# A change to a kernel

A Trainium2 kernel in raw Bass. Each change is traced through the code before it is run; then its result is given, and at the end why.

## The inputs

From the reference program:

~~~python
D_MODEL = 1024
BATCH = 1
SEQ = 256
DEPTH = 2
CTX_LEN = 256
GRID_W = 64
CONV_DIM = 512
CONV_K = 31
NA_HEADS = 8
HEAD_DIM = 64
NA_DIM = NA_HEADS * HEAD_DIM
NA_KH_MAX = 8
NA_KW = 16
ROPE_THETA = 10000.0
FFN_DIM = 2816
FFN_CONV_K = 3
N_BRANCH = 2
EPS = 1e-6
GLU_END = 2 * CONV_DIM
QKV_END = GLU_END + 3 * NA_DIM
IN_DIM = QKV_END + N_BRANCH * D_MODEL
N_META = 16
A_HEAD_DIM = 64
A_W = D_MODEL // 2
A_HEADS = A_W // A_HEAD_DIM
IDX_HEADS = 8
IDX_DIM = 64
TOPK_MAX = 256
B_HEAD_DIM = 64
B_HALF = B_HEAD_DIM // 2
B_W = D_MODEL // 4
B_HEADS = B_W // B_HEAD_DIM
C_HEAD_DIM = 64
C_W = D_MODEL // 4
C_HEADS = C_W // C_HEAD_DIM
RET_CHUNK = 128
ROPE_BASE = 10000.0
REL_BUCKETS = 32
REL_MAX_DIST = 128
D_FF = 4 * D_MODEL
Q_BLOCK = 128
IN_SIZES = (A_W, A_W, A_W, IDX_HEADS * IDX_DIM, IDX_DIM, IDX_HEADS, B_W, B_W, B_W, C_W, C_W, C_W, C_W)
IN_COLS = sum(IN_SIZES)
_first_inputs = second_inputs
_narrow_inputs = second_inputs
_drawn_inputs = setup_inputs
def setup_inputs(seed=0):
    out = dict(first_inputs(seed))
    for name, value in second_inputs(seed + 1).items():
        if name != "x":
            out[name + "_2"] = value
    return out
def setup_inputs(seed=0):
    import zlib
    import numpy as np
    out = dict(_drawn_inputs(seed))
    spreads = {}
    factors = {'na_rpb': 4.416, 'diff_lambda_2': 3.727}
    for name, (base, spread) in spreads.items():
        noise = np.random.default_rng([zlib.crc32(name.encode()), seed]).standard_normal(out[name].shape)
        drawn = base * np.exp(spread * noise) if base else spread * noise
        out[name] = jnp.asarray(drawn.astype(out[name].dtype))
    for name, factor in factors.items():
        out[name] = (out[name] * factor).astype(out[name].dtype)
    return out
~~~

## The kernel

This version passes the check below. Parts that the changes do not touch are left out, as marked.

~~~python
import math
from contextlib import ExitStack
import concourse.bass as bass
import numpy as np
from concourse import mybir
F32 = mybir.dt.float32
F32R = mybir.dt.float32r
ALU = mybir.AluOpType
ACT = mybir.ActivationFunctionType
AXX = mybir.AxisListType.X
P = 128
D = 1024
DC = D // P
SEQ = 256
CTX = 256
DEPTH = 2
# ... lines 17 to 19 left out
GRID_W = 64
CONV_C = 512 // P
# ... lines 22 to 24 left out
HD = 64
QC = HEADS * HD // P
FF_C = 2816 // P
RPB_PAD = 128
T_BOTH = SEQ + CTX
META = 16
T2 = SEQ + META
TOPK = 64
A_HEADS = 8
IDX_HEADS = 8
B_HEADS = 4
C_HEADS = 4
FF2_C = 4 * D // P
# ... lines 38 to 45 left out
ADA_RING = 8
# ... lines 47 to 68 left out
TAB = {}
# ... lines 70 to 74 left out
    TAB[_name] = (_n, _n + _w)
# ... lines 76 to 79 left out
def build(nc, A, out, marks):
# ... lines 81 to 83 left out
    seen = {}
    sems = {}
    counts = {}
    ctx = ExitStack()
    def sem(name):
        if name not in sems:
            sems[name] = ctx.enter_context(nc.semaphore(name))
            counts[name] = 0
        return sems[name]
    def done(name, key, by=1):
        s = sem(GROUP.get(name, name))
        counts[GROUP.get(name, name)] += by
        assert (name, key) not in seen, (name, key)
        seen[name, key] = counts[GROUP.get(name, name)]
        return s, by
    def again(name, n):
        counts[name] += n
    def after(name, key, plus=0):
        return sem(SAME.get(name, name)), marks.get((name, key), 1) + plus
    with ctx:
        top = [16512]
        def at(name, shape, dt, offset):
            t = nc.alloc_sbuf_tensor_at(name, [P, *shape], dt, offset=offset)
            return t[(slice(None),) * (len(shape) + 1)]
# ... lines 108 to 113 left out
        bank = [ctx.enter_context(nc.psum_tensor(f"bank{i}", [P, 512], F32)) for i in range(8)]
# ... lines 115 to 124 left out
        mod = sb("mod", [DEPTH, 6 * DC, 2])
        a1 = sb("a1", [DEPTH, DC, 2])
        a2 = sb("a2", [DEPTH, DC, 2])
# ... lines 128 to 134 stand in the diff
        top[0] += 12288
        rinv = at("rinv", [512], F32, work + 10240)
        p_x = at("p_x", [2, 512], F32, work)
        p_c = at("p_c", [2, 256], F32, work + 4096)
        pt_x = at("pt_x", [4, 256], F32, work + 6144)
        pt_c = at("pt_c", [2, 256], F32, work + 10240)
        up_a = at("up_a", [2, 512], F32, work)
# ... lines 142 to 149 stand in the diff
        pt1 = at("pt1", [2, 384], F32, work + 7360)
        relu2 = at("relu2", [2, N1 + N2], F32, work + 5184)
        x_at = top[0]
        X = sb("X", [DC, T_BOTH])
# ... lines 154 to 161 left out
        ffa = at("ffa", [FF_C, T_BOTH], F32, g_at)
# ... lines 163 to 167 left out
        V = sb("V", [4, 512])
# ... lines 169 to 180 left out
        u_hi = at("u_hi", [DC, T2], F32R, o)
        u_lo = at("u_lo", [DC, T2], F32R, o + DC * T2 * 4)
        H = at("H", [DC, T2], F32, o + 2 * DC * T2 * 4)
        decay0 = at("decay0", [4, T2], F32, o + 3 * DC * T2 * 4)
        assert 3 * DC * T2 * 4 + 4 * T2 * 4 <= 2 * DC * T_BOTH * 4
        tab2 = at("tab2", [2 * T2 + N1 + N2 + 4 * 384], F32, x_at)
        cos2, sin2, causal = tab2[:, 0:T2], tab2[:, T2:2 * T2], tab2[:, 2 * T2:2 * T2 + N1 + N2]
        decay1 = tab2[:, 2 * T2 + N1 + N2:].rearrange("p (h n) -> p h n", h=4)
# ... lines 189 to 195 left out
        ff2a = at("ff2a", [FF2_C, T2], F32, o)
# ... lines 197 to 203 left out
        wi_w = at("wi_w", [2, DC, 8], F32R, o)
        wi_r = at("wi_r", [DC, 8], F32, o + 512)
# ... lines 206 to 213 left out
        wis, lam = small[:, 32:48], small[:, 96:104]
# ... lines 215 to 218 left out
        by_offset = nc.dram_tensor("rpb_by_offset", (DEPTH, HEADS, 7, GRID_W, RPB_PAD), F32).ap()
        def par(layer, name, c=None, plus=0):
# ... lines 221 to 224 left out
        def par2(layer, name, c):
            return prm2[:, layer, PRM2[name][0] + c:PRM2[name][0] + c + 1]
        first = {}
        n = 0
        for kind, size in (("l1", L1_SLABS), ("l2", L2_SLABS)):
# ... lines 230 to 233 left out
        def streams(ap, layer, lo=0, hi=SEQ):
# ... lines 235 to 238 left out
        def parts(layer):
            return [(s, slice(s * SEQ, (s + 1) * SEQ)) for s in range(2 if layer == 0 else 1)]
        UNITS = [("a", h, 0) for h in range(A_HEADS)] + [("c", h, 0) for h in range(C_HEADS)]
        UNITS += [("b", h, c) for h in range(B_HEADS) for c in range(2)]
        N_UNITS = len(UNITS)
        def unit_steps(t, slab=None):
# ... lines 245 to 265 left out
        for st in L2_PLAN:
# ... lines 267 to 326 left out
            for q in range(reps * 8, N_SLABS):
                rest(q)
# ... lines 329 to 335 stand in the diff
                act.wait_ge(a, n + (0 if it is None else it * (8 // RING) * 16))
                if q >= RING:
                    act.wait_ge(sem("slab_used"), q - RING + 1 + (0 if it is None else it * 8))
                act.activation(w_hi[:, s, :], raw[:, s, :], ACT.Copy).then_inc(sem("w_hi_ready"), 1)
            def ahead(i):
                while nxt[0] <= min(i + RING - 1, N_SLABS - 1):
                    round_weights(nxt[0])
                    nxt[0] += 1
            def copy(dst, src, **kw):
                return act.activation(dst, src, ACT.Copy, **kw)
            tb = A["tables"]
# ... lines 347 to 356 left out
            for layer in range(DEPTH):
                for h in range(HEADS):
                    off = ((layer * HEADS + h) * 15 + 4) * RPB_PAD
                    src = bass.AP(A["rpb"].tensor, off, [[RPB_PAD, 7], [0, GRID_W], [1, RPB_PAD]])
# ... lines 361 to 368 left out
            def load_bias(layer, h):
                for t in range(2):
                    for r in range(2):
                        off = ((layer * HEADS + h) * 7 + 3 - (2 * t + r)) * GRID_W * RPB_PAD + GRID_W - 1
                        src = bass.AP(by_offset.tensor, off, [[RPB_PAD - 1, GRID_W], [GRID_W * RPB_PAD, 4], [1, GRID_W]])
                        act.dma_start(biash[r * GRID_W:(r + 1) * GRID_W, h % 2, t, :]
                                      .rearrange("p (a b) -> p a b", a=4), src)\
# ... lines 376 to 385 stand in the diff
                        act.wait_ge(*after("norm_summed" if summed else "norm_added", (tag, c - 2)))
                    dst = rinv[:, 0:T] if not summed and c == 0 else sq[:, c % 2, 0:T]
                    act.activation(dst, X_[:, c, 0:T], ACT.Square).then_inc(*done("norm_sq", (tag, c)))
                act.wait_ge(*after("norm_summed", (tag, DC - 1)))
                root(rinv[:, 0:T], aux[0][:, 0:T], "norm_root", tag)
            def norm_round(tag, hi, shift, streams_):
                for c in range(DC):
                    act.wait_ge(*after("normed", (tag, c)))
                    for st, cols in streams_:
# ... lines 395 to 398 left out
                        i.then_inc(*(done("norm_hi", (tag, c)) if st == streams_[-1][0] else done("norm_hi_part", (tag, c, st))))
            def network1(layer):
                T = n_tok(layer)
                first_slab = first["l1", layer]
                def shift(row):
                    return lambda c, st: mod[:, layer, row + c, st:st + 1]
# ... lines 405 to 411 stand in the diff
                ahead(first_slab)
                if layer == 0:
# ... lines 414 to 501 left out
                for c in range(CONV_C):
# ... lines 503 to 505 left out
                    copy(cv_hi[:, c, 0:T], sq[:, c % 2, 0:T]).then_inc(*done("conv_hi", (layer, c)))
                for m in range(DC):
                    ahead(s)
# ... lines 509 to 517 stand in the diff
                    for w, buf in enumerate((up_a, up_g)):
                        if it is None:
                            ahead(s + 2 * j + w)
                        else:
                            round_weights(nxt[0] + 2 * b + w, it)
                        act.wait_ge(sem("slab_used"), s + 2 * j + w + 1 + plus * 2)
                        if j >= 2 or it is not None:
                            act.wait_ge(sem("up_out"), base_up + j - 1 + plus)
                        cc = w * FF_C + j
                        wcol, bcol = par(layer, "fdw", 2 * FF_C + cc, plus), par(layer, "fdwb", cc, plus)
                        ps = lin[(2 * b + w) % 4]
                        act.activation(buf[:, b % 2, 0:T], ps[:, 0:T], ACT.Identity, bias=bcol, scale=wcol)\
                            .then_inc(*done("up_mid", (layer, j, w)))
                    act.wait_ge(sem("up_conv"), 2 * (base_up + j + 1) + plus * 2)
# ... lines 532 to 555 stand in the diff
                        act.dma_start(lamp[:, :], A["lam"][0:1, :].to_broadcast((P, P))).then_inc(*done("lam_in", 0, 16))
                        act.dma_start(decay0[0:16, :, :], tb[0:16, TAB["decay0"][0]:TAB["decay0"][1]]
                                      .rearrange("p (h n) -> p h n", h=4)).then_inc(*done("tab2_in", 0, 16))
                        nh = A_HEADS + B_HEADS
                        for r, (lo, n, off) in enumerate(((S1, N1, T2 - 1 - META), (S2, N2, T2 - 1 - META - P), (S0, N0, T2 - 1))):
                            act.dma_start(bias2[:, :, lo:lo + n],
                                          bass.AP(by_distance.tensor, off, [[VLEN - 1, P], [P * VLEN, nh], [1, n]]))\
# ... lines 563 to 572 stand in the diff
                    for b in range(8):
                        down(5 + b, b, it)
                nxt[0] = dn_first + 16
                again("down_hi", 8)
                down(FF_C - 1, 0)
            def network2(layer):
# ... lines 579 to 603 stand in the diff
                        c = k
                        ahead(s + L2_AT[step])
                        act.wait_ge(*after("chunk", (layer, "p2", c)))
                        ps = lin[l2_bank(step)][:, 0:T2]
                        if c >= GC:
                            act.activation(nt[:, c % 2, 0:T2], ps, ACT.Tanh, scale=0.5).then_inc(*done("p2_out", (layer, c)))
# ... lines 610 to 660 left out
                for c in range(4):
# ... lines 662 to 670 stand in the diff
                    if it is None:
                        ahead(s + j)
                    else:
                        round_weights(nxt[0] + b, it)
                    act.wait_ge(sem("slab_used"), s + j + 1 + plus)
                    if it is not None or j >= 2:
# ... lines 677 to 684 stand in the diff
                        ff1(8 + b, b, it)
# ... lines 686 to 704 stand in the diff
                with act.Fori(0, reps) as it:
                    for b in range(8):
                        ff2(7 + b, b, it)
                nxt[0] = f2 + reps * 8
                again("ff2_hi", 8 * (reps - 1))
                for j in range(7 + reps * 8, FF2_C):
                    ff2(j, j)
            for layer in range(DEPTH):
# ... lines 713 to 719 stand in the diff
            def claim(b):
                if b in readers:
                    pe.wait_ge(*after(*readers.pop(b)))
            def weights(i, it=None):
                pe.wait_ge(sem("w_lo_ready"), i + 1 + (0 if it is None else it * 8))
# ... lines 725 to 730 left out
            def chunk(i, b, T, a_hi, a_lo, key, reader, h_key=None):
                weights(i)
                claim(b)
                for k in range(DC):
                    if h_key:
                        pe.wait_ge(*after("norm_lo", (h_key, k)))
                    mm = three(bank[b][:, 0:T], i, k, a_hi[:, k, 0:T], a_lo[:, k, 0:T], k == 0, k == DC - 1)
# ... lines 738 to 740 left out
            def norm_sum(tag, T, summed=True):
                claim(4)
                if not summed:
                    pe.wait_ge(*after("norm_added", (tag, DC - 1)))
                    pe.matmul(aux[0][:, 0:T], ones_d, rinv[:, 0:T], start=True, stop=True)\
                        .then_inc(*done("norm_summed", (tag, DC - 1)))
                for c in range(DC if summed else 0):
                    pe.wait_ge(*after("norm_sq", (tag, c)))
                    pe.matmul(aux[0][:, 0:T], ones_d, sq[:, c % 2, 0:T], start=c == 0, stop=c == DC - 1)\
                        .then_inc(*done("norm_summed", (tag, c)))
                readers[4] = ("norm_root", tag)
            def ada_turn(u):
                pe.wait_ge(*after("ada_part_out", u))
                for j in range(4):
                    mm = pe.matmul(aux[2 + u % 2][:, 2 * j:2 * j + 2], ada_part[:, u % 2, j * P:(j + 1) * P], sel,
# ... lines 756 to 758 left out
            def ada(u):
                claim(6 + u % 2)
                for q in range(4):
                    a = 4 * u + q
                    pe.wait_ge(*ada_landed(a))
                    for j in range(2):
                        k = 2 * q + j
                        g = 32 * (k % 4)
                        mm = pe.matmul(aux[2 + u % 2][g:g + 32, :], cs[:, k, :], ada_raw[:, a % ADA_RING, j * 512:(j + 1) * 512],
                                       start=k < 4, stop=k >= 4, tile_position=(0, g))
                    mm.then_inc(*done("ada_slab_read", a))
                if u and u != ADA_FIRST:
                    ada_turn(u - 1)
                if u == ADA_FIRST - 1:
# ... lines 773 to 779 stand in the diff
                def ada_here(i):
# ... lines 781 to 862 left out
                def up(j, b, it=None):
                    plus = 0 if it is None else it * 4
                    for w in range(2):
                        i = s + 2 * j + w
                        weights(i, it)
                        bk = (2 * b + w) % 4
                        if it is None:
                            claim(bk)
                        else:
                            pe.wait_ge(sem("up_conv"), 2 * (FF_C * layer + j - 2) + w + 1 + plus * 2)
                        for k in range(DC):
                            if j == 0 and w == 0:
                                pe.wait_ge(*after("norm_lo", ((layer, 2), k)))
                            mm = three(bank[bk][:, 0:T], i, k, h_hi[:, k, 0:T], h_lo[:, k, 0:T], k == 0, k == DC - 1)
                        mm.then_inc(*done("slab_used", i))
                for j in range(2):
                    up(j, j)
                with pe.Fori(0, 5) as it:
                    for b in range(4):
# ... lines 882 to 905 stand in the diff
            def rope(layer, c):
                claim(5)
                src = qT[:, c, 0:SEQ] if c < QC else kT[:, c - QC, 0:SEQ]
                pe.wait_ge(*after("qk_out", (layer, c)))
                pe.matmul(aux[1][:, 0:SEQ], perm1, src, start=True, stop=True).then_inc(*done("rope_turn", (layer, c)))
# ... lines 911 to 925 left out
            def turn(layer, h):
# ... lines 927 to 932 left out
                if layer == 0:
                    pe.wait_ge(*after("attn_prob", (layer, h, 3)))
                    for t in range(2):
                        for k in range(2):
                            mm = pe.transpose(aux[2][:, (2 * t + k) * P:(2 * t + k + 1) * P],
# ... lines 938 to 940 left out
            def values(layer, h):
# ... lines 942 to 945 left out
                for k in range(4):
                    mm = pe.matmul(aux[3][r, 0:SEQ], V[:, k, h * HD:(h + 1) * HD], pt_x[:, k, :],
                                   start=k == 0, stop=k == 3)
                if layer == 0:
                    for k in range(2):
                        mm = pe.matmul(aux[3][r, SEQ:T_BOTH], V[:, 2 + k, h * HD:(h + 1) * HD], pt_c[:, k, :],
                                       start=k == 0, stop=k == 1)
                mm.then_inc(*done("attn_pv", (layer, h)))
                readers[7] = ("attn_lo", (layer, h))
# ... lines 955 to 962 stand in the diff
                    if kind == "slab":
                        reader = ("p2_out", (layer, k)) if k < GC else ("gate2", (layer, k))
                        chunk(s + L2_AT[step], l2_bank(step), T2, u_hi, u_lo, (layer, "p2", k), reader,
# ... lines 966 to 1034 left out
                def ff1(j, b, it=None):
                    plus = 0 if it is None else it * 8
                    weights(s + j, it)
                    if it is None:
                        if j < 4:
                            claim(b % 4)
                        else:
                            pe.wait_ge(*after("ff1_out", (layer, j - 4)))
                    else:
                        pe.wait_ge(sem("ff1_out"), FF2_C * layer + j - 3 + plus)
                    for k in range(DC):
                        if j == 0:
                            pe.wait_ge(*after("norm_lo", ((layer, 4), k)))
                        mm = three(lin[b % 4][:, 0:T2], s + j, k, u_hi[:, k, :], u_lo[:, k, :], k == 0, k == DC - 1)
                    mm.then_inc(*done("slab_used", s + j))
                for j in range(8):
                    ff1(j, j)
                with pe.Fori(0, 3) as it:
                    for b in range(8):
# ... lines 1054 to 1076 stand in the diff
            def rope2(layer, c):
                claim(5)
# ... lines 1079 to 1133 left out
            for b, (lo, hi) in enumerate(((0, 512), (512, VLEN))):
                mm = pe.matmul(lin[b][0:12, 0:hi - lo], relb[0:32, :], oneh[0:32, 0, lo:hi], start=True, stop=True)
            mm.then_inc(*done("vec_made", 0))
            readers[0] = readers[1] = ("vec_ready", 0)
            pe.wait_ge(*after("const_in", 1))
            pe.wait_ge(*after("c_silu", 0))
            for layer in range(DEPTH):
# ... lines 1141 to 1147 stand in the diff
                return dve.tensor_tensor(o, a, b, op)
            def ts(o, a, s1, op0, s2=None, op1=None):
# ... lines 1150 to 1158 left out
            def norm_add(tag, c, T):
                dve.wait_ge(*after("norm_sq", (tag, c)))
                if c > 1:
                    dve.wait_ge(*after("norm_added", (tag, c - 1)))
                tt(rinv[:, 0:T], rinv[:, 0:T], sq[:, c % 2, 0:T], ALU.add).then_inc(*done("norm_added", (tag, c)))
            def norm(tag, X_, T, hi, lo, scale, shift, streams_):
                inverse(rinv[:, 0:T], "norm_root", "norm_rinv", tag)
                def rest(c):
                    dve.wait_ge(*after("norm_hi", (tag, c)))
                    for st, cols in streams_:
                        h = hi[:, c, cols].bitcast(F32)
                        if shift is None:
                            i = tt(lo[:, c, cols], nb[:, c % 4, cols], h, ALU.subtract)
                        else:
                            i = stt(lo[:, c, cols], nb[:, c % 4, cols], shift(c, st), h, ALU.add, ALU.subtract)
                        i.then_inc(*(done("norm_lo", (tag, c)) if st == streams_[-1][0] else done("norm_lo_part", (tag, c))))
                for c in range(DC):
                    if c >= 4:
                        dve.wait_ge(*after("norm_lo", (tag, c - 4)))
                    for st, cols in streams_:
                        i = stt(nb[:, c % 4, cols], X_[:, c, cols], scale(c, st), rinv[:, cols], ALU.mult, ALU.mult)
                        i.then_inc(*(done("normed", (tag, c)) if st == streams_[-1][0] else done("normed_part", (tag, c))))
                    if c >= 2:
                        rest(c - 2)
                rest(DC - 2)
                rest(DC - 1)
# ... lines 1185 to 1217 left out
            def network1(layer):
# ... lines 1219 to 1359 left out
                def up(j, b, it=None):
                    plus = 0 if it is None else it * 4
                    for w, buf in enumerate((up_a, up_g)):
                        cc = w * FF_C + j
                        ps = streams(lin[(2 * b + w) % 4], layer)
                        acc = streams(buf[:, b % 2, :], layer)
                        dve.wait_ge(sem("up_mid"), 2 * (base + j) + w + 1 + plus * 2)
                        for t, (o, i) in ((0, (slice(1, SEQ), slice(0, SEQ - 1))), (2, (slice(0, SEQ - 1), slice(1, SEQ)))):
                            wcol = par(layer, "fdw", t * 2 * FF_C + cc, plus)
                            ins = stt(acc[:, :, o], ps[:, :, i], wcol, acc[:, :, o], ALU.mult, ALU.add)
                            if t == 0:
                                ins.then_inc(*done("up_left", (layer, j, w)))
                                dve.wait_ge(sem("up_left"), 2 * (base + j) + w + 1 + plus * 2)
                            else:
                                ins.then_inc(*done("up_conv", (layer, j, w)))
                    dve.wait_ge(sem("up_tanh"), base + j + 1 + plus)
                    t_ = up_t[:, b % 2, 0:T]
                    stt(t_, t_, 1.0, up_g[:, b % 2, 0:T], ALU.add, ALU.mult).then_inc(*done("up_silu", (layer, j)))
# ... lines 1378 to 1410 stand in the diff
                dve.wait_ge(*after("rope2_turn", (layer, c)))
                tt(nt[:, c % 2, 0:T2], aux[1][:, 0:T2], sin2, ALU.mult).then_inc(*done("rope2_part", (layer, c)))
                tt(src, src, cos2, ALU.mult).then_inc(*done("rope2_cos", (layer, c)))
                dve.wait_ge(*after("rope2_part", (layer, c)))
                dve.wait_ge(*after("rope2_cos", (layer, c)))
                tt(src, src, nt[:, c % 2, 0:T2], ALU.add).then_inc(*done("rope2_out", (layer, c)))
# ... lines 1417 to 1461 left out
            def network2(layer):
                if layer == 0:
                    inverse(rinv[:, 0:SEQ], "norm_root", "norm_rinv", ("fin", 1))
                    dve.wait_ge(*after("const2_in", 1))
                    for c in range(DC):
# ... lines 1467 to 1472 stand in the diff
                        dve.wait_ge(*after("lam_sum", (layer, 0)))
                    dve.tensor_tensor_reduce(small[:, 64:96], lamp[:, 64 * j:64 * j + 32], lamp[:, 64 * j + 32:64 * j + 64],
                                             1.0, 0.0, ALU.mult, ALU.add, lam[:, j:j + 1])\
                        .then_inc(*done("lam_sum", (layer, j)))
                lam_i = lambda_init(layer)
                dve.wait_ge(*after("lam_exp", layer))
                tt(lam[:, 4:5], lam[:, 3:4], lam[:, 2:3], ALU.subtract).then_inc(*done("lam_part", (layer, 2)))
                dve.wait_ge(*after("lam_part", (layer, 2)))
                ts(lam[:, 5:6], lam[:, 4:5], lam_i, ALU.subtract).then_inc(*done("lam_part", (layer, 3)))
                a = PRM2["dnorm"][0]
                ts(prm2[:, layer, a:a + 1], prm2[:, layer, a:a + 1], 1.0 - lam_i, ALU.mult).then_inc(*done("lam_part", (layer, 4)))
                a = PRM2["rnorm"][0]
# ... lines 1485 to 1494 stand in the diff
                        dve.wait_ge(*after("wi_made", layer))
                        ts(wis, aux[2][:, 0:16], IDX_HEADS ** -0.5 * 64 ** -0.5, ALU.mult).then_inc(*done("wi_out", layer))
                        if layer == 0:
                            dve.wait_ge(*after("tab2_in", 1))
                        dve.wait_ge(*after("wi_out", layer))
                    elif kind == "index":
                        h = k
                        dve.wait_ge(*after("index_relu", (layer, h)))
                        for t, (lo, n) in enumerate(((S1, N1), (S2, N2))):
                            w = wis[:, 8 * t + h:8 * t + h + 1]
                            src = relu2[:, h % 2, lo:lo + n]
# ... lines 1506 to 1536 left out
                        rope2(layer, QB - 1)
                    elif kind == "S":
# ... lines 1539 to 1545 stand in the diff
                        tt(o_lo[r, h // 2, :], aux[3][r, 0:T2], o_hi[r, h // 2, :].bitcast(F32), ALU.subtract)\
# ... lines 1547 to 1571 left out
                base = FF2_C * layer
                def ff1(j, b, it=None):
                    plus = 0 if it is None else it * 8
                    dve.wait_ge(sem("ff1_relu"), base + j + 1 + plus)
# ... lines 1576 to 1604 stand in the diff
                i.then_inc(*(done("vec_ready", 0) if b else done("vec_part", 0)))
# ... lines 1606 to 1705 left out
        at = {"qa": 0, "ka": 512, "va": 1024, "qi": 1536, "ki": 2048, "qb": 2120, "kb": 2376, "vb": 2632,
              "qc": 2888, "kc": 3144, "vc": 3400, "gc": 3656}
# ... lines 1708 to 1766 left out
    nc, again = emit(marks)
# ... lines 1768 to 1770 left out
~~~

## The check

Each version is built for the chip and then run in the instruction-level simulator with its race detector on. The run must end, and the outputs must be finite and agree with the reference within bounds. A version can fail by a data race, a semaphore race, a deadlock, NaN or inf, wrong values, a read of memory that it has not written, or a refusal by the build. The simulator fills memory that was never written with NaN and refuses most reads of bytes that still belong to an earlier tile. The race detector takes semaphore waits and drains, with what follows from them, as order. Queue order serves between TensorE's matmuls and transposes, except in the row-tile case below; on another engine it does not order a compute instruction's write after an earlier compute instruction's read, whatever the distance. It also counts as data races, when nothing orders them, two engines on one PSUM bank and 32-partition quadrant, reads included; two matmuls from different row tiles of one tiling mode into one bank and quadrant; and two Pool instructions in which different Q7 cores both read or both write the same 16 partitions, the cores being counted from each operand's start partition. A wait on an engine's compute instruction covers its earlier compute instructions. Most reads of SBUF or PSUM bytes last written under another tensor's name are refused, padding included.

## Change 1, to the kernel above

~~~diff
--- before.py
+++ after.py
@@ -128,7 +128,9 @@
         gh = sb("gh", [DEPTH, 2, DC, 2])
         small = sb("small", [128])
         eps = sb("eps", [8])
+        sq_at = top[0]
         sq = sb("sq", [2, 512])
+        nb_at = top[0]
         nb = sb("nb", [4, 512])
         nt, nr = nb[:, 0:2, :], nb[:, 2:4, :]
         work = top[0]
@@ -142,8 +144,8 @@
         up_g = at("up_g", [2, 512], F32, work + 4096)
         up_t = at("up_t", [2, 512], F32, work + 8192)
         glu_t = at("glu_t", [2, 512], F32, work)
-        dn_hi = at("dn_hi", [2, 512], F32R, work)
-        dn_lo = at("dn_lo", [2, 512], F32R, work + 4096)
+        dn_hi = at("dn_hi", [2, 512], F32R, nb_at)
+        dn_lo = at("dn_lo", [2, 512], F32R, nb_at + 4096)
         ada_part = at("ada_part", [2, 512], F32, work + 4096)
         p2 = at("p2", [3, S_ALL], F32, work)
         pt0 = at("pt0", [2, T2], F32, work + 5184)
@@ -329,7 +331,6 @@
         @block.scalar
         def _(act):
             nxt = [0]
-            summed_slab = [0]
             def round_weights(q, it=None):
                 i, s = q, q % RING
                 a, n = landed(i)
@@ -376,10 +377,10 @@
                             .then_inc(*done(f"bias_in{h % 2}", (layer, h, t, r), 16))
             def root(dst, mean, name, key):
                 act.activation(dst, mean, ACT.Sqrt, bias=eps[:, 0:1]).then_inc(*done(name, key))
-            def norm(tag, X_, T, k_ready, summed=True):
+            def norm(tag, X_, T, k_ready, summed=True, slab=None):
                 for c in range(DC):
-                    if not summed:
-                        ahead(summed_slab[0] + c)
+                    if slab is not None:
+                        ahead(slab + c)
                     if k_ready:
                         act.wait_ge(*after(*k_ready(c)))
                     if c >= (2 if summed else 3):
@@ -405,7 +406,7 @@
                 if layer == 0:
                     act.wait_ge(*after("x_in", 0))
                     act.wait_ge(*after("eps_set", 0))
-                norm((layer, 1), X, T_BOTH, None if layer == 0 else lambda c: ("down_out", (layer - 1, c)))
+                norm((layer, 1), X, T_BOTH, None if layer == 0 else lambda c: ("down_out", (layer - 1, c)), layer == 0)
                 if layer == 0:
                     for u in range(ADA_FIRST):
                         ada_copy(u)
@@ -509,9 +510,8 @@
                     act.wait_ge(*after("merged", (layer, m)))
                     copy(y_hi[:, m, 0:T], nr[:, m % 2, 0:T]).then_inc(*done("merge_hi", (layer, m)))
                     s += 1
-                summed_slab[0] = s
                 s += DC
-                norm((layer, 2), X, T, lambda c: ("mix_out", (layer, c)), summed=False)
+                norm((layer, 2), X, T, lambda c: ("mix_out", (layer, c)), False, s - DC)
                 norm_round((layer, 2), h_hi, shift(3 * DC), parts(layer))
                 def up(j, b, it=None):
                     plus = 0 if it is None else it * 4
@@ -532,24 +532,17 @@
                     act.activation(up_t[:, b % 2, 0:T], up_g[:, b % 2, 0:T], ACT.Tanh)\
                         .then_inc(*done("up_tanh", (layer, j)))
                 base_up = FF_C * layer
-                for j in range(2):
-                    up(j, j)
-                up_first = nxt[0]
-                with act.Fori(0, 5) as it:
-                    for b in range(4):
-                        up(2 + b, b, it)
-                nxt[0] = up_first + 40
-                again("up_mid", 4 * 2 * 4)
-                again("up_tanh", 4 * 4)
-                s += 2 * FF_C
+                s_down = s + 2 * FF_C
                 def down(j, b, it=None):
                     plus = 0 if it is None else it * 8
                     if it is not None or j >= 2:
-                        act.wait_ge(sem("slab_used"), s + j - 1 + plus)
+                        act.wait_ge(sem("slab_used"), s_down + j - 1 + plus)
                     src = ffa[:, j, 0:T] if it is None else ffa[:, bass.ds(j + plus, 1), 0:T].rearrange("p a t -> p (a t)")
-                    if j == 0:
+                    if j < 2:
+                        act.wait_ge(*after("up_out", (layer, j)))
+                    if j == 2:
                         act.wait_ge(*after("up_all", layer))
-                    if j == 1 and layer == DEPTH - 1:
+                    if j == 2 and layer == DEPTH - 1:
                         act.wait_ge(*after("vec_out", 0))
                         act.dma_start(H[:, :, 0:META], A["meta"]).then_inc(*done("meta_in", 0, 16))
                         act.dma_start(wi_r[:, :, :], A["wi"][0]).then_inc(*done("wi_in", 0, 16))
@@ -563,10 +556,25 @@
                                 .then_inc(*done("bias2_in", r, 16))
                     copy(dn_hi[:, j % 2, 0:T], src).then_inc(*done("down_hi", (layer, j)))
                     if it is None:
-                        ahead(s + j)
+                        if j >= 2:
+                            ahead(s_down + j)
                     else:
                         round_weights(nxt[0] + b, it)
-                for j in range(5):
+                for j in range(2):
+                    up(j, j)
+                for j in range(2):
+                    down(j, j)
+                up_first = nxt[0]
+                with act.Fori(0, 5) as it:
+                    for b in range(4):
+                        up(2 + b, b, it)
+                nxt[0] = up_first + 40
+                again("up_mid", 4 * 2 * 4)
+                again("up_tanh", 4 * 4)
+                s += 2 * FF_C
+                ahead(s)
+                ahead(s + 1)
+                for j in range(2, 5):
                     down(j, j)
                 dn_first = nxt[0]
                 with act.Fori(0, 2) as it:
@@ -579,25 +587,22 @@
                 s = first["l2", layer]
                 tag = ("n2", layer)
                 if layer == 0:
-                    norm(("fin", 1), X, SEQ, lambda c: ("down_out", (1, c)))
-                    for c in range(DC):
-                        act.wait_ge(*after("fin1", c))
-                    act.dma_start(tab2[:, :], tb[:, TAB["cos2"][0]:TAB["decay1"][1]]).then_inc(*done("tab2_in", 1, 16))
+                    norm(("fin", 1), X, SEQ, lambda c: ("down_out", (1, c)), False)
                     act.wait_ge(*after("meta_in", 0))
-                    act.wait_ge(*after("wi_in", 0))
                 else:
                     act.dma_start(lamp[:, :], A["lam"][layer:layer + 1, :].to_broadcast((P, P)))\
                         .then_inc(*done("lam_in", layer, 16))
-                    act.wait_ge(*after("ff2_out", (0, DC - 1)))
                     act.dma_start(wi_r[:, :, :], A["wi"][layer]).then_inc(*done("wi_in", layer, 16))
-                    act.wait_ge(*after("wi_in", layer))
-                act.wait_ge(*after("lam_sum", (layer, 1)))
-                act.activation(lam[:, 2:4], lam[:, 0:2], ACT.Exp).then_inc(*done("lam_exp", layer))
-                copy(wi_w[:, 0, :, :], wi_r[:, :, :]).then_inc(*done("wi_hi", layer))
-                norm((layer, 3), H, T2, None if layer == 0 else lambda c: ("ff2_out", (0, c)))
+                norm((layer, 3), H, T2, lambda c: ("fin1", c) if layer == 0 else ("ff2_out", (0, c)), layer == 0)
+                if layer == 0:
+                    act.dma_start(tab2[:, :], tb[:, TAB["cos2"][0]:TAB["decay1"][1]]).then_inc(*done("tab2_in", 1, 16))
                 ahead(s)
                 both = [(0, slice(0, T2))]
                 norm_round((layer, 3), u_hi, None, both)
+                act.wait_ge(*after("wi_in", layer))
+                copy(wi_w[:, 0, :, :], wi_r[:, :, :]).then_inc(*done("wi_hi", layer))
+                act.wait_ge(*after("lam_sum", (layer, 1)))
+                act.activation(lam[:, 2:4], lam[:, 0:2], ACT.Exp).then_inc(*done("lam_exp", layer))
                 for step in L2_PLAN:
                     kind, k = step[0:2]
                     if kind == "slab":
@@ -662,9 +667,8 @@
                     act.wait_ge(*after("bc_normed", (layer, c)))
                     copy(o_hi[:, 4 + c, :], nr[:, c % 2, 0:T2]).then_inc(*done("bc_hi", (layer, c)))
                 s += L2_FRONT + 8
-                summed_slab[0] = s
+                norm((layer, 4), H, T2, lambda c: ("mix2_out", (layer, c)), False, s)
                 s += DC
-                norm((layer, 4), H, T2, lambda c: ("mix2_out", (layer, c)), summed=False)
                 norm_round((layer, 4), u_hi, None, both)
                 def ff1(j, b, it=None):
                     plus = 0 if it is None else it * 8
@@ -677,8 +681,26 @@
                         act.wait_ge(sem("ff1_out"), base + j - 1 + plus)
                     act.activation(up_t[:, b % 2, 0:T2], lin[b % 4][:, 0:T2], ACT.Relu).then_inc(*done("ff1_relu", (layer, j)))
                 base = FF2_C * layer
+                s_ff2 = s + FF2_C
+                def ff2(j, b, it=None):
+                    plus = 0 if it is None else it * 8
+                    if it is not None or j >= 2:
+                        act.wait_ge(sem("slab_used"), s_ff2 + j - 1 + plus)
+                    src = ff2a[:, j, :] if it is None else ff2a[:, bass.ds(j + plus, 1), :].rearrange("p a t -> p (a t)")
+                    if j < 2:
+                        act.wait_ge(*after("ff1_out", (layer, j)))
+                    if j == 2:
+                        act.wait_ge(*after("ff1_all", layer))
+                    copy(dn_hi[:, j % 2, 0:T2], src).then_inc(*done("ff2_hi", (layer, j)))
+                    if it is None:
+                        if j >= 2:
+                            ahead(s_ff2 + j)
+                    else:
+                        round_weights(nxt[0] + b, it)
                 for j in range(8):
                     ff1(j, j)
+                for j in range(2):
+                    ff2(j, j)
                 f1 = nxt[0]
                 with act.Fori(0, 3) as it:
                     for b in range(8):
@@ -686,19 +708,9 @@
                 nxt[0] = f1 + 24
                 again("ff1_relu", 16)
                 s += FF2_C
-                def ff2(j, b, it=None):
-                    plus = 0 if it is None else it * 8
-                    if it is not None or j >= 2:
-                        act.wait_ge(sem("slab_used"), s + j - 1 + plus)
-                    src = ff2a[:, j, :] if it is None else ff2a[:, bass.ds(j + plus, 1), :].rearrange("p a t -> p (a t)")
-                    if j == 0:
-                        act.wait_ge(*after("ff1_all", layer))
-                    copy(dn_hi[:, j % 2, 0:T2], src).then_inc(*done("ff2_hi", (layer, j)))
-                    if it is None:
-                        ahead(s + j)
-                    else:
-                        round_weights(nxt[0] + b, it)
-                for j in range(7):
+                ahead(s)
+                ahead(s + 1)
+                for j in range(2, 7):
                     ff2(j, j)
                 reps = 3 if layer == 0 else 2
                 f2 = nxt[0]
@@ -713,7 +725,7 @@
                 network1(layer)
             for layer in range(DEPTH):
                 network2(layer)
-            norm(("fin", 2), H, T2, lambda c: ("ff2_out", (1, c)))
+            norm(("fin", 2), H, T2, lambda c: ("ff2_out", (1, c)), False)
         @block.tensor
         def _(pe):
             readers = {}
@@ -773,7 +785,7 @@
                     ada_turn(u)
             def network1(layer):
                 T = n_tok(layer)
-                norm_sum((layer, 1), T_BOTH)
+                norm_sum((layer, 1), T_BOTH, summed=layer == 0)
                 if layer == 0:
                     for u in range(ADA_BUBBLE):
                         ada(u)
@@ -882,24 +894,30 @@
                         up(2 + b, b, it)
                 again("slab_used", 4 * 8)
                 s += 2 * FF_C
-                pe.wait_ge(*after("up_all", layer))
-                def down(j, b, it=None):
+                def down(j, ms, it=None):
                     plus = 0 if it is None else it * 8
                     weights(s + j, it)
                     pe.wait_ge(sem("down_lo"), FF_C * layer + j + 1 + plus)
-                    for m in range(DC):
+                    for m in ms:
                         if j == 0:
                             claim(m)
                         mm = three(bank[m][:, 0:T], s + j, m, dn_hi[:, j % 2, 0:T], dn_lo[:, j % 2, 0:T],
                                    j == 0, j == FF_C - 1)
-                    mm.then_inc(*done("slab_used", s + j))
-                for j in range(5):
-                    down(j, j)
+                        if j == FF_C - 1 and m < DC - 1:
+                            mm.then_inc(*done("down_sum", (layer, m)))
+                    return mm
+                down(0, range(4, DC))
+                down(1, range(4, DC))
+                pe.wait_ge(*after("up_all", layer))
+                down(0, range(4)).then_inc(*done("slab_used", s))
+                down(1, range(4)).then_inc(*done("slab_used", s + 1))
+                for j in range(2, 5):
+                    down(j, range(DC)).then_inc(*done("slab_used", s + j))
                 with pe.Fori(0, 2) as it:
                     for b in range(8):
-                        down(5 + b, b, it)
+                        down(5 + b, range(DC), it).then_inc(*done("slab_used", s + 5 + b))
                 again("slab_used", 8)
-                down(FF_C - 1, 0)
+                down(FF_C - 1, range(DC)).then_inc(*done("slab_used", s + FF_C - 1))
                 seen["chunk", (layer, "down")] = counts["slab_used"]
                 for m in range(DC):
                     readers[m] = ("down_out", (layer, m))
@@ -955,8 +973,8 @@
             def network2(layer):
                 s = first["l2", layer]
                 if layer == 0:
-                    norm_sum(("fin", 1), SEQ)
-                norm_sum((layer, 3), T2)
+                    norm_sum(("fin", 1), SEQ, summed=False)
+                norm_sum((layer, 3), T2, summed=layer == 0)
                 fresh = True
                 for step in L2_PLAN:
                     kind, k = step[0:2]
@@ -1054,23 +1072,29 @@
                         ff1(8 + b, b, it)
                 again("slab_used", 16)
                 s += FF2_C
-                pe.wait_ge(*after("ff1_all", layer))
-                def ff2(j, b, it=None):
+                def ff2(j, ms, it=None):
                     plus = 0 if it is None else it * 8
                     weights(s + j, it)
                     pe.wait_ge(sem("ff2_lo"), FF2_C * layer + j + 1 + plus)
-                    for m in range(DC):
+                    for m in ms:
                         if j == 0:
                             claim(m)
                         mm = three(bank[m][:, 0:T2], s + j, m, dn_hi[:, j % 2, 0:T2], dn_lo[:, j % 2, 0:T2], j == 0, j == FF2_C - 1)
-                    mm.then_inc(*done("slab_used", s + j))
-                for j in range(7):
-                    ff2(j, j)
+                        if j == FF2_C - 1 and m < DC - 1:
+                            mm.then_inc(*done("ff2_sum", (layer, m)))
+                    return mm
+                ff2(0, range(4, DC))
+                ff2(1, range(4, DC))
+                pe.wait_ge(*after("ff1_all", layer))
+                ff2(0, range(4)).then_inc(*done("slab_used", s))
+                ff2(1, range(4)).then_inc(*done("slab_used", s + 1))
+                for j in range(2, 7):
+                    ff2(j, range(DC)).then_inc(*done("slab_used", s + j))
                 with pe.Fori(0, 3) as it:
                     for b in range(8):
-                        ff2(7 + b, b, it)
+                        ff2(7 + b, range(DC), it).then_inc(*done("slab_used", s + 7 + b))
                 again("slab_used", 16)
-                ff2(FF2_C - 1, 0)
+                ff2(FF2_C - 1, range(DC)).then_inc(*done("slab_used", s + FF2_C - 1))
                 seen["chunk", (layer, "ff2")] = counts["slab_used"]
                 for m in range(DC):
                     readers[m] = ("ff2_out", (layer, m))
@@ -1141,7 +1165,7 @@
                 network1(layer)
             for layer in range(DEPTH):
                 network2(layer)
-            norm_sum(("fin", 2), T2)
+            norm_sum(("fin", 2), T2, summed=False)
         @block.vector
         def _(dve):
             def tt(o, a, b, op):
@@ -1378,33 +1402,40 @@
                     dve.wait_ge(sem("up_silu"), base + j + 1 + plus)
                     dst = ffa[:, j, 0:T] if it is None else ffa[:, bass.ds(j + plus, 1), 0:T].rearrange("p a t -> p (a t)")
                     tt(dst, t_, up_a[:, b % 2, 0:T], ALU.mult).then_inc(*done("up_out", (layer, j)))
+                def down(j, b, it=None):
+                    plus = 0 if it is None else it * 8
+                    dve.wait_ge(sem("down_hi"), base + j + 1 + plus)
+                    src = ffa[:, j, 0:T] if it is None else ffa[:, bass.ds(j + plus, 1), 0:T].rearrange("p a t -> p (a t)")
+                    tt(dn_lo[:, j % 2, 0:T], src, dn_hi[:, j % 2, 0:T].bitcast(F32), ALU.subtract)\
+                        .then_inc(*done("down_lo", (layer, j)))
                 for j in range(2):
                     up(j, j)
+                for j in range(2):
+                    down(j, j)
                 with dve.Fori(0, 5) as it:
                     for b in range(4):
                         up(2 + b, b, it)
                 for n, k in (("up_left", 32), ("up_conv", 32), ("up_silu", 16), ("up_out", 16)):
                     again(n, k)
                 seen["up_all", layer] = counts["up_out"]
-                def down(j, b, it=None):
-                    plus = 0 if it is None else it * 8
-                    dve.wait_ge(sem("down_hi"), base + j + 1 + plus)
-                    src = ffa[:, j, 0:T] if it is None else ffa[:, bass.ds(j + plus, 1), 0:T].rearrange("p a t -> p (a t)")
-                    tt(dn_lo[:, j % 2, 0:T], src, dn_hi[:, j % 2, 0:T].bitcast(F32), ALU.subtract)\
-                        .then_inc(*done("down_lo", (layer, j)))
-                for j in range(5):
+                for j in range(2, 5):
                     down(j, j)
                 with dve.Fori(0, 2) as it:
                     for b in range(8):
                         down(5 + b, b, it)
                 again("down_lo", 8)
                 down(FF_C - 1, 0)
-                dve.wait_ge(*after("chunk", (layer, "down")))
+                ps = parts(layer)
+                tag = (layer + 1, 1) if layer + 1 < DEPTH else ("fin", 1)
+                n_norm = T_BOTH if layer + 1 < DEPTH else SEQ
                 for m in range(DC):
-                    ps = parts(layer)
+                    dve.wait_ge(*(after("down_sum", (layer, m)) if m < DC - 1 else after("chunk", (layer, "down"))))
                     for st, cols in ps:
                         i = stt(X[:, m, cols], bank[m][:, cols], gh[:, layer, 1, m, st:st + 1], X[:, m, cols], ALU.mult, ALU.add)
                         i.then_inc(*(done("down_out", (layer, m)) if st == ps[-1][0] else done("down_part", (layer, m))))
+                    if m >= 2:
+                        norm_add(tag, m - 1, n_norm)
+                norm_add(tag, DC - 1, n_norm)
                 seen["down_done", layer] = seen["down_out", (layer, DC - 1)]
             def rope2(layer, c):
                 src = pj[:, c, :]
@@ -1467,6 +1498,10 @@
                         stt(H[:, c, META:T2], X[:, c, 0:SEQ], fin_g[:, 0, c:c + 1], rinv[:, 0:SEQ], ALU.mult, ALU.mult)\
                             .then_inc(*done("fin1", c))
                     dve.wait_ge(*after("meta_in", 0))
+                def gain(name):
+                    return lambda c, st: par2(layer, name, c)
+                both = [(0, slice(0, T2))]
+                norm((layer, 3), H, T2, u_hi, u_lo, gain("nmix"), None, both)
                 dve.wait_ge(*after("lam_in", layer))
                 for j in range(2):
                     if j:
@@ -1485,10 +1520,6 @@
                 ts(prm2[:, layer, a:a + 2], prm2[:, layer, a:a + 2], 0.5, ALU.mult).then_inc(*done("lam_part", (layer, 5)))
                 dve.wait_ge(*after("wi_hi", layer))
                 tt(wi_w[:, 1, :, :], wi_r[:, :, :], wi_w[:, 0, :, :].bitcast(F32), ALU.subtract).then_inc(*done("wi_lo", layer))
-                def gain(name):
-                    return lambda c, st: par2(layer, name, c)
-                both = [(0, slice(0, T2))]
-                norm((layer, 3), H, T2, u_hi, u_lo, gain("nmix"), None, both)
                 for step in L2_PLAN:
                     kind, k = step[0:2]
                     if kind == "wi":
@@ -1539,7 +1570,8 @@
                         biased_max(layer, k)
                     elif kind == "T":
                         probabilities(layer, k)
-                    elif kind == "V" and UNITS[k][0] == "a":
+                    if (kind == "T" and k and UNITS[k - 1][0] == "a"):
+                        k = k - 1
                         h = UNITS[k][1]
                         r = slice((h % 2) * HD, (h % 2) * HD + HD)
                         dve.wait_ge(*after("unit_out", (layer, k)))
@@ -1576,29 +1608,35 @@
                     dst = ff2a[:, j, :] if it is None else ff2a[:, bass.ds(j + plus, 1), :].rearrange("p a t -> p (a t)")
                     t_ = up_t[:, b % 2, 0:T2]
                     tt(dst, t_, t_, ALU.mult).then_inc(*done("ff1_out", (layer, j)))
-                for j in range(8):
-                    ff1(j, j)
-                with dve.Fori(0, 3) as it:
-                    for b in range(8):
-                        ff1(8 + b, b, it)
-                again("ff1_out", 16)
-                seen["ff1_all", layer] = counts["ff1_out"]
                 def ff2(j, b, it=None):
                     plus = 0 if it is None else it * 8
                     dve.wait_ge(sem("ff2_hi"), base + j + 1 + plus)
                     src = ff2a[:, j, :] if it is None else ff2a[:, bass.ds(j + plus, 1), :].rearrange("p a t -> p (a t)")
                     tt(dn_lo[:, j % 2, 0:T2], src, dn_hi[:, j % 2, 0:T2].bitcast(F32), ALU.subtract)\
                         .then_inc(*done("ff2_lo", (layer, j)))
-                for j in range(7):
+                for j in range(8):
+                    ff1(j, j)
+                for j in range(2):
+                    ff2(j, j)
+                with dve.Fori(0, 3) as it:
+                    for b in range(8):
+                        ff1(8 + b, b, it)
+                again("ff1_out", 16)
+                seen["ff1_all", layer] = counts["ff1_out"]
+                for j in range(2, 7):
                     ff2(j, j)
                 with dve.Fori(0, 3) as it:
                     for b in range(8):
                         ff2(7 + b, b, it)
                 again("ff2_lo", 16)
                 ff2(FF2_C - 1, 0)
-                dve.wait_ge(*after("chunk", (layer, "ff2")))
+                tag = (layer + 1, 3) if layer + 1 < DEPTH else ("fin", 2)
                 for m in range(DC):
+                    dve.wait_ge(*(after("ff2_sum", (layer, m)) if m < DC - 1 else after("chunk", (layer, "ff2"))))
                     tt(H[:, m, :], bank[m][:, 0:T2], H[:, m, :], ALU.add).then_inc(*done("ff2_out", (layer, m)))
+                    if m >= 2:
+                        norm_add(tag, m - 1, T2)
+                norm_add(tag, DC - 1, T2)
             dve.wait_ge(*after("vec_made", 0))
             for b, (lo, hi) in enumerate(((0, 512), (512, VLEN))):
                 i = tt(vec[0:12, lo:hi], lin[b][0:12, 0:hi - lo], oneh[0:12, 1, lo:hi], ALU.add)
~~~

### Trace

1. Diff in order.
   - `dn_hi`/`dn_lo` move from `work` to `nb_at`; `sq_at` is unused.
   - ACT `norm` takes `slab`. Norms (1,1), fin1, (1,3) and fin2 become unsummed.
   - ACT, DVE and PE run `down`/`ff2` trips 0 and 1 early.
   - PE splits those trips into banks 4-7, then 0-3, and adds `down_sum`/`ff2_sum`.
   - DVE adds `norm_add` inside the output loops.
   - Layer-2 `lam`/`wi` work follows the norm. The ACT wait on `ff2_out (0, DC-1)` before the `wi_r` DMA goes.
   - DVE's `o_lo` for "a" units moves from step V to step T of the next unit.

2. Space and names. `nb` is 4*512*4 = 8192 bytes; `dn_hi` and `dn_lo` take 4096 each, exactly the same bytes. Each trip writes `dn_hi[:, j % 2, 0:T]` before reading it under that name. The next norm writes `nb` with `stt` before ACT reads it. No byte is read under a stale name.

3. Does ACT's first `dn_hi` copy race with `nb` readers? DVE's `rest(c)` reads `nb`, and so does ACT's `norm_round`. The copy waits `up_out (layer, 0)`, a DVE instruction behind all of `norm`. DVE's `rest` had waited `norm_hi`, so ACT's own reads are covered too. DVE's `dn_lo` write waits `down_hi`. At the other end, `normed` writes `nb` after DVE waited `chunk (layer, "down")`, PE's last read. The same chain holds through `ff1_out` and `chunk (layer, "ff2")`.

4. Weight ring in `down`. With s the first up slab, `ahead(s+3)` leaves nxt = s+3+RING. Trips 0 and 1 skip `ahead`; the loop adds 40, giving s+43+RING. After s += 44, `ahead(s)` rounds slab s+RING-1, needing `slab_used` >= s, which is all up slabs. `ahead(s+1)` rounds s+RING, needing s+1, PE's increment after `down(0, range(4))`. PE needs `up_all` for that, and ACT has already issued every `up_tanh`. No cycle. For ff: s+7+RING, plus 24, is s+31+RING; after s += 32 the same two rounds follow.

5. Counts. ACT `down_hi`: 2+3+8 traced, 8 by `again`, 1 last = 22 = FF_C. In a middle trip, j=5+b with it=1 waits `slab_used` >= s_down+j-1+8. `ff2_hi` keeps its traced total, 2+5 in place of 7. PE increments slab s, then s+1, then s+2 onward: one each, in order. ACT trip 2 waits s_down+1, so slab 0 was read in both halves before `dn_hi[0]` is rewritten.

6. PE halves. Could banks 4-7 still have readers when `down(0, range(4, DC))` starts before `up_all`? Each is claimed at j == 0, and up uses `lin`, banks 0-3. Banks 0-3 are claimed after `up_all`, behind DVE's last `up_conv` reads, which follow ACT's `up_mid`. Start is set only on each bank's j == 0 matmul, and no bank is shared by two groups, so the clearing of written-bits described in the Trainium skill's PSUM page harms nothing.

7. Output loop. PE's last trip increments `down_sum` on matmuls 0..6 and `slab_used` on matmul 7. The Trainium skill's TensorE page says matmuls complete in program order, so `down_sum (layer, m)` means bank m is final. DVE reads bank m while PE writes bank m+1: different banks. The loop indices 5..12 and 7..14 never equal 21 or 31 while tracing, so no stray increment is emitted.

8. Norm chain. DVE at m=2 runs `norm_add(tag, 1)`, waiting `norm_sq 1`, which needs `down_out 1`, already issued. ACT at c=3 reuses `sq[1]` after `norm_added 1`; that needs only `down_out 2` to be out, and c=3 waits `down_out 3` as well. DVE m=3 issues `down_out 3` before its `norm_add 2`. At the end, `norm_add 7` waits `norm_sq 7`; ACT's c=7 waits `norm_added 5`. No cycle. Adds cover c=1..6 in the loop and 7 after. PE waits `norm_added 7` and sums once.

9. `rinv` lies at work+10240, over `up_t[1]`. ACT's c=0 square waits `down_out`, behind DVE's last `up_t` read. Widths agree: T_BOTH for (1,1), SEQ for fin1, T2 for (1,3) and fin2. PE's and ACT's summed flags match at every tag.

10. Layer-0 norm 3 waits `fin1 c`, then squares `H` into `sq`; `meta_in` was waited. The root writes `rinv` after all `fin1` reads. The `tab2` DMA over `X` comes after those waits as well, so X's readers are done.

11. Moved lam/wi. DVE norm needs `norm_hi` from ACT's `norm_round`, which precedes ACT's waits on `wi_in` and `lam_sum`. DVE then issues `lam_sum` and waits `lam_exp` and `wi_hi`. Both queues advance.

12. Does layer 1's `wi_r` DMA overwrite live `ff2a`? `wi_r` is at `o + 512`, `ff2a` at `o`, with seven lines between that may reset `o`; they are left out. The other `wi_r` load starts while `ffa` is live, so it lies outside `ffa`. ACT's last ff2 wait orders slab 29 or 30 of PE, not DVE's last `ff2a` read. If `ff2a` lies within the `ffa` area, nothing overlaps; the printed lines do not settle it. An older `wi_r` reader, `wi_lo`, is long done.

13. `o_lo` at T. T for k=1..8 handles units 0..7, so all eight "a" units are covered. Before `tt`, DVE waits `unit_out (layer, k-1)`. PE's next use of bank 7 goes through its registered reader, now issued after `probabilities(k)`. Probabilities of k need scores, not the values of k. Plan order is left out.

14. Weighing. The counts, bank handovers and norm chain close. The riskiest new access is `dn_hi` on `nb`, closed by `act.wait_ge(*after("up_out", (layer, j)))`. What remains is the `wi_r` DMA without its former wait, whose address is unseen, and the plan order. The forecast is a pass, with a data race as the main alternative.

Verdict before the run: it passes the check (chance of passing: 77 in 100).

### Result

The version passed the check.

## Why change 1 passed

A near version read memory that it had not written, or went out of bounds:

~~~text
RuntimeError: Attempt to read data for sbuf tensor dn_hi_75 (id: 32) accessed memory that's potentially conflicting with
  - sq_64 (line 106, 
~~~

From that version to this one:

~~~diff
--- before.py
+++ after.py
@@ -145,6 +145,6 @@
         up_t = at("up_t", [2, 512], F32, work + 8192)
         glu_t = at("glu_t", [2, 512], F32, work)
-        dn_hi = at("dn_hi", [2, 512], F32R, sq_at)
-        dn_lo = at("dn_lo", [2, 512], F32R, nb_at)
+        dn_hi = at("dn_hi", [2, 512], F32R, nb_at)
+        dn_lo = at("dn_lo", [2, 512], F32R, nb_at + 4096)
         ada_part = at("ada_part", [2, 512], F32, work + 4096)
         p2 = at("p2", [3, S_ALL], F32, work)
~~~

The fragile place is the end of `down` and `ff2`. `down_sum` and `ff2_sum` now release each bank while PE is still in its last trip. That trip is j = 21 or 31, so slot `j % 2` = 1, read for all eight m. After banks 0 and 1, DVE has issued `down_out` 0 and 1. ACT may then square chunk 1 of the unsummed norm into `sq[:, c % 2, 0:T]`, again slot 1, while PE still reads `dn_hi[:, 1]` for later banks.

The near version put `dn_hi` at `sq_at`. Its message names exactly a read of `dn_hi_75` conflicting with `sq_64`. The trip and chunk are likely; the message does not give them.

Here `dn_hi = at("dn_hi", [2, 512], F32R, nb_at)` and `dn_lo` fill the 8192 bytes of `nb`. The next norm writes `nb` only after `inverse(...)`. By then DVE has waited `after("chunk", (layer, "down"))` or the `ff2` one, which the last matmul (m = 7) signals. At the start of the overlap, `act.wait_ge(*after("up_out", (layer, j)))` and its `ff1_out` twin put the first copy behind the earlier norm's `nb` reads. The deciding rule, that most reads of bytes last written under another tensor's name are refused, a matmul's read of `dn_hi` among them, comes from the check and the message.

On a chip. No chip run of this version is shown, and a pass in the simulator leaves that open.

The trace in hindsight. The forecast was right. Step 3 decided it: it followed `nb` at both ends, through `up_out` or `ff1_out` and through `chunk`. Step 8 traced the early squares into `sq` but did not set them against the last matmul trip, which is the hazard the near run exposed; with `dn_hi` on `nb` it does not arise. Steps 12 and 13 rested on left-out lines, the value of `o` for `wi_r` and the order of `L2_PLAN`. Step 6's claim that up uses banks 0-3 is borne out by PE's `up`, which writes `bank[bk]` with `bk = (2 * b + w) % 4`, although the definition of `lin` is not printed. The pass settles both open doubts for the checker: the `wi_r` DMA without its old wait, and `o_lo` moved to the next T.

To carry over. When a change releases accumulated banks one by one so that the next stage starts inside the last matmul trip, check every buffer the next stage writes early against the operands that trip still reads. An aliased operand belongs on bytes that the next stage first rewrites after the final matmul that reads them is known complete.
